# A change to a kernel

A Trainium2 kernel in Tile. Each change is traced through the code before it is run; then its result is given, and at the end why.

## The inputs

From the reference program:

~~~python
D_MODEL = 1024
BATCH = 1
SEQ = 256
DEPTH = 1
CTX_LEN = 256
GRID_W = 64
NORM_EPS = 1e-6
CHUNK = 64
N_BRANCHES = 3
NEG_BIG = -1e30
TINY = 1e-20
S5_GROUPS = 16
S5_GROUP_CH = 16
S5_WIDTH = S5_GROUPS * S5_GROUP_CH
S5_STATE = 64
S5_DT_MIN = 1e-3
S5_DT_MAX = 1e-1
GLA_HEADS = 4
GLA_DK = 64
GLA_DV = 128
GLA_KW = GLA_HEADS * GLA_DK
GLA_VW = GLA_HEADS * GLA_DV
GLA_GATE_RANK = 16
GLA_GATE_NORM = 16.0
HGRN_HEADS = 4
HGRN_EXPAND = 64
HGRN_DV = 64
HGRN_KW = HGRN_HEADS * HGRN_EXPAND
HGRN_VW = HGRN_HEADS * HGRN_DV
N_EXPERTS = 16
N_EXPERT_GROUPS = 4
EXPERTS_PER_GROUP = N_EXPERTS // N_EXPERT_GROUPS
TOP_K = 2
EXPERT_FF = 512
IN_SPLITS = (S5_WIDTH, GLA_KW, GLA_KW, GLA_VW, GLA_VW, 2 * GLA_GATE_RANK, HGRN_KW, 2 * HGRN_KW, HGRN_VW, HGRN_VW, N_BRANCHES * D_MODEL)
IN_WIDTH = S5_WIDTH + 2 * GLA_KW + 2 * GLA_VW + 2 * GLA_GATE_RANK + 3 * HGRN_KW + 2 * HGRN_VW + N_BRANCHES * D_MODEL
kernel_name = 'hybrid_s5_gla_hgrn2_moe_dit'
~~~

## The kernel

This version passes the check below. Parts that the changes do not touch are left out, as marked.

~~~python
import math
from contextlib import ExitStack
import concourse.bass as bass
import concourse.tile as tile
from concourse import mybir
from concourse._compat import with_exitstack
F32 = mybir.dt.float32
F32R = mybir.dt.float32r
BF16 = mybir.dt.bfloat16
I32 = mybir.dt.int32
U32 = mybir.dt.uint32
U8 = mybir.dt.uint8
AF = mybir.ActivationFunctionType
OP = mybir.AluOpType
AX = mybir.AxisListType
PSUM = bass.MemoryType.PSUM
D = 1024
KD = D // 128
NT = 256
NX = 256
EPS = 1e-6
TINY = 1e-20
NEG = 1e30
NE = 16
CAP = 64
LV = (1, 2, 4, 8, 16, 32, 64)
C_S5, C_Q, C_K, C_V, C_R, C_CODE, C_QH, C_FH, C_IH, C_OH, C_G = (
    0, 256, 512, 768, 1280, 1792, 1824, 2080, 2592, 2848, 3104)
@with_exitstack
def tile_hybrid(ctx: ExitStack, tc: tile.TileContext, I, out, dbg=None):
    nc = tc.nc
    V, G, S, P = nc.vector, nc.gpsimd, nc.scalar, nc.tensor
    dbg = dbg or {}
    def pool(name, bufs=1, **kw):
        return tc.tile_pool(name=name, bufs=bufs, **kw)
    const = ctx.enter_context(pool("const"))
    psum = ctx.enter_context(pool("psum", bufs=8, space=PSUM))
    ring = ctx.enter_context(pool("ring", bufs=4))
    def bank(shape=(128, 512), dt=F32):
        return psum.tile(list(shape), dt, name="ps", tag="ps")
    def dump(name, ap):
        if name in dbg:
            nc.sync.dma_start(dbg[name], ap)
    def tt(out, a, b, op, eng=None):
        (eng or V).tensor_tensor(out=out, in0=a, in1=b, op=op)
    ident = const.tile([128, 128], F32)
    G.memset(ident, 0.0)
    G.affine_select(out=ident, in_=ident, pattern=[[-1, 128]], compare_op=OP.not_equal,
                    fill=1.0, base=0, channel_multiplier=1)
    idx = const.tile([128, 128], I32)
    G.iota(idx, pattern=[[1, 128]], base=0, channel_multiplier=0)
    idp = const.tile([128, 128], I32)
    G.iota(idp, pattern=[[0, 128]], base=0, channel_multiplier=1)
    xr = const.tile([128, 128], I32)
    tt(xr, idx, idp, OP.bitwise_xor)
    masks = const.tile([128, len(LV), 128], U8)
    ge = const.tile([128, 128], F32)
    for i, m in enumerate(LV):
        V.tensor_scalar(ge, xr, float(m), None, op0=OP.is_ge)
        V.scalar_tensor_tensor(masks[:, i, :], xr, float(2 * m), ge, op0=OP.is_lt, op1=OP.mult)
    zeros = const.tile([128, 256], F32)
    G.memset(zeros, 0.0)
    mhalf = const.tile([128, 8], F32)
    G.memset(mhalf, -0.5)
    headsel = const.tile([128, 2], F32)
# ... lines 66 to 72 left out
    rows = ep.tile([128, 128], F32)
    r0 = 0
    off = {}
    def add_rows(name, n):
        nonlocal r0
        ap = I[name]
        src = bass.AP(tensor=ap.tensor, offset=ap.offset, ap=[[128, n], [1, 128]])
        nc.scalar.dma_start(rows[r0:r0 + n, :], src)
        off[name] = r0
        r0 += n
# ... lines 83 to 86 left out
    ls = ep.tile([16, 2], F32)
# ... lines 88 to 90 left out
    vt = const.tile([128, 128], F32)
    V.tensor_copy(vt[:, 0:r0], vt_ps[:, 0:r0])
    def col(name, n=None):
        o = off[name]
        return vt[:, o:o + (n or 1)]
    xin = {}
    for part, nm in ((0, "ctx"), (1, "x")):
        for i in range(2):
            t = ep.tile([128, D], F32, name="xin", tag="xin", bufs=4)
            nc.sync.dma_start(t, I[nm][0, 128 * i:128 * i + 128, :])
            xin[part, i] = t
    def wload(src, shape):
        t = ring.tile([128, 2048], F32, name="w", tag="w")
        v = t
        if len(shape) == 2:
            v = t[:].rearrange("p (a b) -> p a b", a=shape[0])
        nc.sync.dma_start(v, src)
        return v
    w_mod = I["w_mod"][0]
    def load_wmod(g):
        return [wload(w_mod[128 * k:128 * k + 128, 2048 * g:2048 * g + 2048], (2048,)) for k in range(KD)]
    w_in = I["w_in"][0].rearrange("(k p) f -> p k f", p=128)
    def load_win(c0):
        return wload(w_in[:, :, c0:c0 + 256], (KD, 256))
    sgc = ep.tile([128, 16], F32)
    S.activation(sgc, vt[:, 0:16], AF.Sigmoid)
    sc = const.tile([128, KD, 32], F32)
    G.memset(sc, 0.0)
    tt(sc[:, :, 0:2].rearrange("p k r -> p r k"), vt[:, 0:16].rearrange("p (r k) -> p r k", r=2),
       sgc[:].rearrange("p (r k) -> p r k", r=2), OP.mult)
    mT = const.tile([128, 48, 2], F32)
    mrow = {}
    def modulation(g, wts, pool_, tag="mr"):
        ps = bank()
        for k in range(KD):
            for jj in range(4):
                P.matmul(ps[32 * jj:32 * jj + 32, :], sc[:, k, :], wts[k][:, 512 * jj:512 * jj + 512],
                         start=(k == 0), stop=(k == KD - 1))
        mr = pool_.tile([128, 512], F32, name="mr", tag=tag)
        S.activation(mr, ps, AF.Copy)
        mrow[g] = mr
        tp = bank()
        for i in range(4):
            P.transpose(tp[:, 128 * i:128 * i + 128], mr[:, 128 * i:128 * i + 128], ident)
        tt(mT[:, 16 * g:16 * g + 16, :].rearrange("p (j i) r -> p j i r", i=4),
           tp[:].rearrange("p (i j r) -> p j i r", i=4, j=4)[:, :, :, 0:2],
           vt[:, off["b_mod"] + 16 * g:off["b_mod"] + 16 * g + 16].rearrange("p (j i) -> p j i", i=4)
           [:, :, :, None].to_broadcast([128, 4, 4, 2]), OP.add)
    wm0 = load_wmod(0)
    lb = const.tile([128, 4], F32)
    hl = col("hgrn_lower", 2)
    hd = ep.tile([128, 2], F32)
    tt(hd, hl, hl, OP.subtract)
    he = ep.tile([128, 2], F32)
    S.activation(he, hd, AF.Exp)
    hr = ep.tile([128, 2], F32)
    V.reciprocal(hr, he)
    hp = ep.tile([128, 2], F32)
    tt(hp, he, hr, OP.mult)
    tt(lb[:, 0:2], hp, hp, OP.subtract)
    V.tensor_scalar(lb[:, 2:4], lb[:, 0:2], -1.0, 1.0, op0=OP.mult, op1=OP.add)
    dtr = tp_.tile([16, 128], F32)
# ... lines 153 to 155 left out
    sm = s5p.tile([128, 56, 16], F32)
    n_sm = [0]
    def small():
        n_sm[0] += 1
        return sm[:, n_sm[0] - 1, :]
# ... lines 161 to 166 left out
    MAGIC = 12582912.0
    C1, C2, C3 = 6.28125, 1.9350051879882812e-3, 3.0199160501e-7
    PI_C = 3.1415925
    def trig(dst, shift_turn, shift):
        kk, rr = small(), small()
        V.tensor_scalar(kk, th, 1.0 / (2 * math.pi), shift_turn, op0=OP.mult, op1=OP.add)
        V.tensor_scalar(kk, kk, MAGIC, None, op0=OP.add)
        V.tensor_scalar(kk, kk, -MAGIC, None, op0=OP.add)
        V.scalar_tensor_tensor(rr, kk, -C1, th, op0=OP.mult, op1=OP.add)
        V.scalar_tensor_tensor(rr, kk, -C2, rr, op0=OP.mult, op1=OP.add)
        V.scalar_tensor_tensor(rr, kk, -C3, rr, op0=OP.mult, op1=OP.add)
        if shift:
            V.tensor_scalar(rr, rr, shift, None, op0=OP.add)
        V.tensor_scalar(rr, rr, PI_C, -PI_C, op0=OP.min, op1=OP.max)
        S.activation(dst, rr, AF.Sin)
# ... lines 182 to 188 left out
    def cmul(or_, oi, xr_, xi, yr, yi, a, b, e1=None, e2=None):
        e1, e2 = e1 or V, e2 or V
        tt(a, xr_, yr, OP.mult, e1)
        tt(b, xi, yi, OP.mult, e1)
        tt(or_, a, b, OP.subtract, e1)
        tt(a, xr_, yi, OP.mult, e2)
        tt(b, xi, yr, OP.mult, e2)
        tt(oi, a, b, OP.add, e2)
# ... lines 197 to 218 left out
    b_nat = tp_.tile([128, 2, 8, 16], F32)
    c_ps = bank()
    for ri, (bn, cn) in enumerate((("s5_b_re", "s5_c_re"), ("s5_b_im", "s5_c_im"))):
        nc.scalar.dma_start(b_nat[:, ri], I[bn][0].rearrange("(a g) p h -> (g p) a h", g=2))
        c_nat = tp_.tile([16, 8, 128], F32, name="c_nat", tag="c_nat")
# ... lines 224 to 227 left out
    C = s5p.tile([128, 2, 8, 16], F32)
# ... lines 229 to 231 left out
    def dp(t):
        return t.rearrange("p (d a) -> p d a", d=2)[:, :, :, None].to_broadcast([128, 2, 8, 16])
    def bd(t):
        return t[:, None, :, :].to_broadcast([128, 2, 8, 16])
    w1 = tp_.tile([128, 2, 8, 16], F32)
    w2 = tp_.tile([128, 2, 8, 16], F32)
    w3 = tp_.tile([128, 2, 8, 16], F32)
    w4 = tp_.tile([128, 2, 8, 16], F32)
    bb = tp_.tile([128, 2, 2, 8, 16], F32)
# ... lines 241 to 246 left out
    def big():
        return s5p.tile([128, 2, 8, 2, 128], F32, name="big", tag="big", bufs=3)
# ... lines 249 to 252 left out
    def jg(t, d, ri, j, g):
        return t[64 * g:64 * g + 64, d, :, ri, 32 * j + 16 * g:32 * j + 16 * g + 16]
# ... lines 255 to 284 left out
    cpad = tp_.tile([128, 8, 2, 32], F32)
# ... lines 286 to 289 left out
    R = s5p.tile([128, 2, 16, 64], F32)
# ... lines 291 to 299 left out
    ra = tp_.tile([128, 16, 32], F32)
    rb_ = tp_.tile([128, 16, 32], F32)
# ... lines 302 to 314 left out
    cf = s5p.tile([128, 2, 8, 64], F32)
# ... lines 316 to 334 left out
    tT = s5p.tile([128, 8, 4, 32], F32)
    d0 = tp_.tile([32, 8, 32], F32)
    S.activation(d0, ev[96:128, 0], AF.Copy)
    tt(d0, d0, ev[0:32, 1], OP.add)
    for j in range(4):
        rj = slice(32 * j, 32 * j + 32)
        V.tensor_copy(tT[rj, :, j, :], d0)
        for i in range(4):
            if i > j:
                S.activation(tT[rj, :, i, :], ev[32 * (3 - (i - j)):32 * (3 - (i - j)) + 32, 0], AF.Copy)
            elif i < j:
                S.activation(tT[rj, :, i, :], ev[32 * (j - i):32 * (j - i) + 32, 1], AF.Copy)
    modulation(0, wm0, ep)
    gm = col("norm_mix_g", 8)
    Amix = const.tile([128, 2, 8], F32)
    for r in range(2):
        V.scalar_tensor_tensor(Amix[:, r], mT[:, 8:16, r], 1.0, gm, op0=OP.add, op1=OP.mult)
    def rstd_of(src, n, m, pool_, scr):
        ss = pool_.tile([128, m], F32, name="ss", tag="ss", bufs=2)
        for i in range(m):
            S.activation(scr, src(i), AF.Square, accum_out=ss[:, i:i + 1])
        t = pool_.tile([128, m], F32, name="sst", tag="sst", bufs=2)
        V.tensor_scalar(t, ss, 1.0 / n, EPS, op0=OP.mult, op1=OP.add)
        r = pool_.tile([128, m], F32, name="rs", tag="rs", bufs=2)
        tt(r, t, mhalf[:, 0:m], OP.pow, G)
        return r
    mid = ExitStack()
    up = mid.enter_context(pool("u"))
    uh = up.tile([128, KD, 512], F32R)
    ul = up.tile([128, KD, 512], F32R)
    for part in range(2):
        scr = ep.tile([128, D], F32, name="scr", tag="scr")
        rs = rstd_of(lambda i: xin[part, i], D, 2, const, scr)
        for i in range(2):
# ... lines 369 to 371 left out
            for q in range(2):
# ... lines 373 to 375 left out
                ut = ep.tile([128, 4, 128], F32, name="ut", tag="ut", bufs=2)
                r = 1 - part
                for k in range(4):
                    kk = q * 4 + k
                    V.tensor_scalar(ut[:, k, :], ps[:, 128 * k:128 * k + 128], Amix[:, r, kk:kk + 1],
                                    mT[:, kk, r:r + 1], op0=OP.mult, op1=OP.add)
                hs = uh[:, q * 4:q * 4 + 4, t0:t0 + 128]
                S.activation(hs, ut, AF.Copy)
                tt(ul[:, q * 4:q * 4 + 4, t0:t0 + 128], ut, hs.bitcast(F32), OP.subtract, G)
    setup.close()
    early.close()
    spp = mid.enter_context(pool("split"))
    def split(src, shape):
        h = spp.tile(list(shape), F32R, name="wh", tag="wh", bufs=2)
        S.activation(h, src, AF.Copy)
        l = spp.tile(list(shape), F32R, name="wl", tag="wl", bufs=2)
        tt(l, src, h[:].bitcast(F32), OP.subtract)
        return h, l
    def proj(wt, j, t0=0, t1=512):
        h, l = split(wt[:, :, 128 * j:128 * j + 128], (128, KD, 128))
        ps = bank()
        o = ps[:, 0:t1 - t0]
        for k in range(KD):
            P.matmul(o, h[:, k, :], uh[:, k, t0:t1], start=(k == 0), stop=False)
            P.matmul(o, h[:, k, :], ul[:, k, t0:t1], start=False, stop=False)
            P.matmul(o, l[:, k, :], uh[:, k, t0:t1], start=False, stop=(k == KD - 1))
        return o
    inp = mid.enter_context(pool("inp"))
    us = s5p.tile([128, 2, 512], F32)
    U = s5p.tile([128, 8, 128], F32)
    w = load_win(C_S5)
    for ct in range(2):
        ps = proj(w, ct)
        S.activation(us[:, ct, :], ps, AF.Copy)
        for j in range(4):
            for pl in range(4):
                (V if pl % 2 else G).tensor_copy(U[32 * j:32 * j + 32, ct * 4 + pl, :],
                                                 us[32 * pl:32 * pl + 32, ct, j::4])
    kg = inp.tile([128, 2, 512], F32)
    w = load_win(C_K)
    for a in range(2):
        S.activation(kg[:, a, :], proj(w, a), AF.Copy)
    wcode = ring.tile([128, 2048], F32, name="w", tag="w")[:, 0:256].rearrange("p (k f) -> p k f", k=KD)
    nc.sync.dma_start(wcode, w_in[:, :, C_CODE:C_CODE + 32])
    ps = bank()
    for k in range(KD):
        j = k % 4
        for z, u_ in enumerate((uh, ul)):
            P.matmul(ps[32 * j:32 * j + 32, :], wcode[:, k, :], u_[:, k, :].bitcast(F32),
                     start=(k < 4 and z == 0), stop=(k >= 4 and z == 1))
    codeT = inp.tile([128, 512], F32)
    V.tensor_copy(codeT, ps)
    gup = inp.tile([128, 512], F32)
    G.memset(gup, 0.0)
    for j in range(4):
        for d in range(2):
            nc.scalar.dma_start(gup[32 * j + 16 * d:32 * j + 16 * d + 16, 256 * d:256 * d + 256],
                                I["gla_gate_up"][0, d])
    vg = inp.tile([128, 4, 512], F32, name="vg", tag="vg")
    for half in range(2):
        w = load_win(C_V + 256 * half)
        pv = [bank() for _ in range(4)]
        for kq in range(2):
            h, l = split(w[:, 4 * kq:4 * kq + 4, :], (128, 4, 256))
            for i in range(4):
                ts = slice(128 * i, 128 * i + 128)
                for k in range(4):
                    kk = 4 * kq + k
                    o = pv[i][:, 0:256]
                    P.matmul(o, uh[:, kk, ts], h[:, k, :], start=(kk == 0), stop=False)
                    P.matmul(o, uh[:, kk, ts], l[:, k, :], start=False, stop=False)
                    P.matmul(o, ul[:, kk, ts], h[:, k, :], start=False, stop=(kk == 7))
        for i in range(4):
            S.activation(vg[:, i, 256 * half:256 * half + 256], pv[i][:, 0:256], AF.Copy)
    qg = inp.tile([128, 2, 256], F32)
    w = load_win(C_Q)
    for a in range(2):
        V.tensor_scalar(qg[:, a, :], proj(w, a, 256), 0.125, None, op0=OP.mult)
    qh = inp.tile([128, 2, 256], F32)
    w = load_win(C_QH)
    for a in range(2):
        ps = proj(w, a, 256)
        sg = inp.tile([128, 256], F32, name="sg", tag="sg", bufs=2)
        S.activation(sg, ps, AF.Sigmoid)
        tt(qh[:, a, :].rearrange("p (w r) -> p r w", r=4), ps.rearrange("p (r w) -> p r w", r=4),
           sg[:].rearrange("p (r w) -> p r w", r=4), OP.mult)
    w = load_win(C_IH)
    vh = inp.tile([128, 4, 256], F32, name="vh", tag="vh")
    for a in range(2):
        ihT = inp.tile([128, 512], F32, name="ihT", tag="ihT")
        ps = proj(w, a)
        S.activation(ihT[:, 0:256], ps[:, 0:256], AF.Copy)
        S.activation(ihT[:, 256:512].rearrange("p (w r) -> p r w", r=4),
                     ps[:, 256:512].rearrange("p (r w) -> p r w", r=4), AF.Copy)
        ps = bank()
        for i in range(4):
            P.transpose(ps[:, 128 * i:128 * i + 128], ihT[:, 128 * i:128 * i + 128], ident)
        V.tensor_copy(vh[:, :, 128 * a:128 * a + 128], ps[:].rearrange("p (i f) -> p i f", i=4))
    yh, yl = {}, {}
    def put_y(k, j, y, t):
        yh[k], yl[k] = t[:, j, 0, :], t[:, j, 1, :]
        S.activation(yh[k], y, AF.Copy)
        tt(yl[k], y, yh[k].bitcast(F32), OP.subtract)
    Y = big()
    Yv = Y[:].rearrange("p d a r q -> p (d a r q)").rearrange("p (d r t a c) -> p d r t a c", d=2, r=2, t=2, a=8)
    tmp = [s5p.tile([128, 4, 2, 64], F32, name=f"rt{i}") for i in range(4)]
# ... lines 482 to 502 left out
    X = Xb[:].rearrange("p d a r q -> p (d a r q)")[:, 0:2080].rearrange("p (d r a c) -> p d r a c", d=2, r=2, a=8)
    def rev(ap, n):
        return bass.AP(tensor=ap.tensor, offset=ap.offset + n - 1, ap=[list(ap.ap[0]), [-1, n]])
    def run_scan(d, ri, t):
        y = Yv[:, d, ri, t].rearrange("p a c -> p (a c)")
        c_ = cf[:, d].rearrange("p a c -> p (a c)")
        if d == 0:
            V.tensor_tensor_scan(y, c_, y, 0.0, OP.mult, OP.add)
        else:
            V.tensor_tensor_scan(rev(y, 512), rev(c_, 512), rev(y, 512), 0.0, OP.mult, OP.add)
    i1 = s5p.tile([128, 8], F32)
    i2 = s5p.tile([128, 8], F32)
    yi0 = s5p.tile([128, 2, 8], F32)
# ... lines 516 to 554 left out
    ys = s5p.tile([128, 2, 256], F32, name="ys", tag="rt0")
# ... lines 556 to 562 left out
    sq = s5p.tile([128, 2, 256], F32, name="sq", tag="rt1")
    S.activation(sq, ys, AF.Square)
    V.tensor_scalar(sq, sq, 0.044715, 1.0, op0=OP.mult, op1=OP.add)
    tt(sq, sq, ys, OP.mult)
    S.activation(sq, sq, AF.Sigmoid, scale=2.0 * math.sqrt(2.0 / math.pi))
    tt(ys, ys, sq, OP.mult)
    glw = s5p.tile([128, 2, 256], F32)
    nc.sync.dma_start(glw, I["s5_glu_w"][0].rearrange("(k p) f -> p k f", p=128))
    ysp = inp.tile([128, 2, 2, 256], F32R)
    for a in range(2):
        ps = bank()
        for k in range(2):
            P.matmul(ps[:, 0:256], glw[:, k, 128 * a:128 * a + 128], ys[:, k, :], start=(k == 0), stop=(k == 1))
        S.activation(sq[:, a, :], ps[:, 0:256], AF.Sigmoid,
                     bias=vt[:, off["s5_glu_b"] + a:off["s5_glu_b"] + a + 1])
        tt(sq[:, a, :], ys[:, a, :], sq[:, a, :], OP.mult)
        put_y(a, a, sq[:, a, :], ysp)
    dump("y_s5", sq)
    s5x.close()
    late = ctx.enter_context(pool("late", side="right"))
    xs = late.tile([128, 2, D], F32)
    nc.scalar.dma_start(xs, I["x"].rearrange("b (i p) d -> p (b i) d", p=128))
    sx = ExitStack()
    sp = sx.enter_context(pool("scan", side="right"))
    mg = sp.tile([128, 8, 256], F32)
    fg = sp.tile([128, 2, 2, 512], F32, name="fg", tag="fA")
    for d in range(2):
        for a in range(2):
# ... lines 591 to 593 left out
            zz = sp.tile([128, 512], F32, name="zz", tag="mxkc")
            V.tensor_scalar(zz, z, bcol, 0.0, op0=OP.add, op1=OP.min)
            ab = sp.tile([128, 512], F32, name="ab", tag="mxpp")
# ... lines 597 to 601 left out
    def mixer(nm, q, kk, ff, vv, dv, c_out, c_norm, y0, perm):
        nh = 4
        def T(shape, name, **kw):
            return sp.tile(list(shape), F32, name=nm + name, tag="mx" + name, **kw)
# ... lines 606 to 632 left out
        AT = T((128, 2, 4, 256), "at")
# ... lines 634 to 698 left out
        on = sp.tile([128, 2, 4 * dv], F32, name=nm + "on", tag="mxkt")
        scr = T((128, dv), "scr")
# ... lines 701 to 713 left out
        ysp_ = inp.tile([128, nf, 2, 256], F32R, name=nm + "ysp", tag="v" + nm)
        for b in range(nf // 2):
            w = load_win(c_out + 256 * b)
            for a in range(2):
                ft = 2 * b + a
                pj = proj(w, a, 256)
                sg = sp.tile([128, 256], F32, name="sgo", tag="sgo")
                S.activation(sg, pj, AF.Sigmoid)
                gs = sp.tile([128, 256], F32, name="gso", tag="gso")
# ... lines 723 to 726 left out
                yt = sp.tile([128, 256], F32, name="yt", tag="sgo")
# ... lines 728 to 738 left out
    fh = sp.tile([128, 2, 2, 512], F32)
    kh = sp.tile([128, 2, 2, 512], F32)
# ... lines 741 to 752 left out
    ngl = inp.tile([128, 2], F32)
# ... lines 754 to 758 left out
    w_br = {}
    def gates(b, dst):
        for dq in range(4):
            w = load_win(C_G + 1024 * b + 256 * dq)
            for a in range(2):
                dst(2 * dq + a, proj(w, a, 256))
    def branch(nm, k0, kn):
        kb = min(kn, 2)
        ws = []
# ... lines 768 to 770 left out
        for dt_ in range(8):
            h = spp.tile([128, kn, 128], F32R, name="wh", tag="wh", bufs=2)
            l = spp.tile([128, kn, 128], F32R, name="wl", tag="wl", bufs=2)
# ... lines 774 to 785 left out
    def gate_to(t):
        def f(i, ps):
            S.activation(t[:, i, :], ps, AF.Sigmoid)
        return f
# ... lines 790 to 793 left out
    def merge_b(i, ps):
        g_ = sp.tile([128, 256], F32, name="gt", tag="gt", bufs=2)
        S.activation(g_, ps, AF.Sigmoid)
        dt_, o = next(br_g)
        tt(g_, g_, o, OP.mult)
        tt(mg[:, dt_, :], mg[:, dt_, :], g_, OP.add, G)
    gates(1, merge_b)
    gate2 = sp.tile([128, 8, 256], F32, name="gate2", tag="fA")
    gates(2, gate_to(gate2))
    m_h = sp.tile([128, 8, 256], F32R, name="m_h", tag="mxat")
    m_l = sp.tile([128, 8, 256], F32R, name="m_l", tag="kh")
# ... lines 805 to 809 left out
    bc = late.tile([128, 4, 128], F32)
# ... lines 811 to 813 left out
    def bcast_row(src, pool_, name, tag=None):
        t = pool_.tile([128, D], F32, name=name, tag=tag or name)
        nc.scalar.dma_start(t, bass.AP(tensor=src.tensor, offset=src.offset, ap=[[0, 128], [1, D]]))
        return t
    m2 = bcast_row(I["b_mod"][0, 2 * D:3 * D], sp, "m2", "fh")
    rbb = const.tile([128, NE], F32)
    nc.scalar.dma_start(rbb, bass.AP(tensor=I["router_b"].tensor, offset=I["router_b"].offset, ap=[[0, 128], [1, NE]]))
    rw = const.tile([128, KD, NE], F32)
    nc.scalar.dma_start(rw, I["router_w"].rearrange("(k p) e -> p k e", p=128))
    def add_rows_b(g, dst, j0):
        for hf in range(2):
            ps = bank()
            P.matmul(ps, bc[:, j0 + hf, :], mrow[g], start=True, stop=True)
            tt(dst[:, 512 * hf:512 * hf + 512], dst[:, 512 * hf:512 * hf + 512], ps, OP.add)
# ... lines 828 to 830 left out
    Aff = const.tile([128, 8], F32)
# ... lines 832 to 834 left out
    for hf in range(2):
        for kq in range(2):
            w = wload(w_out[512 * kq:512 * kq + 512, 512 * hf:512 * hf + 512].rearrange("(k p) f -> p k f", p=128), (4, 512))
            for k2 in range(2):
                oh_, ol_ = split(w[:, 2 * k2:2 * k2 + 2, :], (128, 2, 512))
                for k in range(2):
                    kk = 4 * kq + 2 * k2 + k
                    for i in range(2):
# ... lines 843 to 847 left out
                        P.matmul(acc_o[i], m_l[:, kk, ts], oh_[:, k, :], start=False, stop=(kk == 7))
        fs = slice(512 * hf, 512 * hf + 512)
        for i in range(2):
            mt = sp.tile([128, 512], F32, name="mt", tag="mxkc")
            tt(mt, acc_o[i], m2[:, fs], OP.mult)
            tt(xs[:, i, fs], xs[:, i, fs], mt, OP.add)
    dump("h", xs)
    sx.close()
    mid.close()
    moe = ctx.enter_context(pool("moe"))
    ring2 = ctx.enter_context(pool("ring2", bufs=9, side="right"))
    zh = moe.tile([128, 2, D], F32R)
    zl = moe.tile([128, 2, D], F32R)
    vTt = moe.tile([128, KD, 256], F32, name="vTt", tag="tmp8")
    scr = moe.tile([128, D], F32, name="scr2", tag="scr2")
    rs = rstd_of(lambda i: xs[:, i, :], D, 2, const, scr)
    for i in range(2):
        zt = moe.tile([128, D], F32, name="zt", tag="zt", bufs=2)
        V.tensor_scalar(zt, xs[:, i, :], rs[:, i:i + 1], None, op0=OP.mult)
        for q in range(2):
            ps = bank()
            for k in range(4):
                P.transpose(ps[:, 128 * k:128 * k + 128], zt[:, (q * 4 + k) * 128:(q * 4 + k) * 128 + 128], ident)
            for k in range(4):
                kk = q * 4 + k
                V.tensor_scalar(vTt[:, kk, 128 * i:128 * i + 128], ps[:, 128 * k:128 * k + 128], Aff[:, kk:kk + 1],
                                mT[:, 24 + kk, 0:1], op0=OP.mult, op1=OP.add)
        S.activation(zh[:, i, :], zt, AF.Copy)
# ... lines 876 to 881 left out
    def rtile(shape, name, dt=F32):
        return rt.tile(list(shape), dt, name=name)
# ... lines 884 to 886 left out
    V.tensor_reduce(out=mx, in_=lg, op=OP.max, axis=AX.X)
    tt(lg, lg, mx[:, :, None].to_broadcast([128, 2, NE]), OP.subtract)
    S.activation(lg, lg, AF.Exp)
    V.tensor_reduce(out=mx, in_=lg, op=OP.add, axis=AX.X)
# ... lines 891 to 909 left out
    V.tensor_reduce(out=gx, in_=g1, op=OP.max, axis=AX.X)
# ... lines 911 to 916 left out
    V.tensor_reduce(out=gx, in_=g2, op=OP.min, axis=AX.X)
# ... lines 918 to 936 left out
    gates = rtile((128, 2, NE), "gates")
    tt(gates, probs, chosen, OP.mult)
    V.tensor_reduce(out=mx, in_=gates, op=OP.add, axis=AX.X)
# ... lines 940 to 957 left out
    cv_ = pps[:, 2, :].rearrange("p (a e) -> p a e", e=2)
    cf_ = rtile((128, NE), "cf_")
    V.tensor_copy(cf_, pps[:, 2, :])
    cv_ = cf_[:].rearrange("p (a e) -> p a e", e=2)
    tt(cnt, cv_[:, :, 0], cv_[:, :, 1], OP.max)
    m5 = bcast_row(I["b_mod"][0, 5 * D:6 * D], moe, "m5")
    fgn = bcast_row(I["final_norm_g"], moe, "fgn")
    add_rows_b(2, m5, 2)
    acc = moe.tile([128, 2, D], F32, name="acc")
    G.memset(acc, 0.0)
    nload = [0]
    def eload(src, shape):
        p_, n_ = (ring, 4) if nload[0] % 13 >= 9 else (ring2, 9)
        nload[0] += 1
        t = p_.tile([128, 2048], F32, name="w", tag="w")
        v = t[:].rearrange("p (a b) -> p a b", a=shape[0])
        nc.sync.dma_start(v, src)
        return v
    def expert_pass(pr_, wu, wd, j):
        def T(shape, name, dt=F32, bufs=1):
            return moe.tile(list(shape), dt, name=name, tag="x" + name, bufs=bufs)
        e0 = 2 * pr_
        pm = posm[:, :, e0:e0 + 2]
        if j:
            pj = T((128, 2, 2), "pj")
            V.tensor_scalar(pj, pm, float(-CAP * j), None, op0=OP.add)
            pm = pj[:]
        oh = T((128, 2, 128), "oh", F32R, 2)
        for i in range(2):
            tt(oh[:, i, :].rearrange("p (e s) -> p e s", e=2), iof[:, None, :].to_broadcast([128, 2, CAP]),
               pm[:, i, :, None].to_broadcast([128, 2, CAP]), OP.is_equal)
        xg = T((128, KD, 128), "xg", F32, 2)
        for q in range(2):
            ps = bank()
            for k in range(4):
                kk = 4 * q + k
                n = 0
                for i in range(2):
                    for z in (zh, zl):
                        P.matmul(ps[:, 128 * k:128 * k + 128], z[:, i, 128 * kk:128 * kk + 128], oh[:, i, :],
                                 start=(n == 0), stop=(n == 3))
                        n += 1
            for k in range(4):
                kk = 4 * q + k
                V.tensor_scalar(xg[:, kk, :], ps[:, 128 * k:128 * k + 128], Aff[:, kk:kk + 1], mT[:, 24 + kk, 0:1],
                                op0=OP.mult, op1=OP.add)
        tp = bank()
        for i in range(2):
            P.transpose(tp[:, 128 * i:128 * i + 128], oh[:, i, :].bitcast(F32), ident)
        gp = bank((128, NE))
        for i in range(2):
            P.matmul(gp, oh[:, i, :].bitcast(F32), gates[:, i, :], start=(i == 0), stop=(i == 1))
        ohT = T((128, 256), "ohT", F32R, 2)
        S.activation(ohT, tp[:, 0:256], AF.Copy)
        gsl = T((128, 1), "gsl", F32, 2)
        for e in range(2):
            V.tensor_copy(gsl[64 * e:64 * e + 64, :], gp[64 * e:64 * e + 64, e0 + e:e0 + e + 1])
        pg, pu = bank(), bank()
        for k in range(KD):
            for e in range(2):
                w_ = wu[e][k // 2]
                es = slice(64 * e, 64 * e + 64)
                P.matmul(pg[es, :], xg[:, k, es], w_[:, k % 2, 0:512], start=(k == 0), stop=(k == KD - 1))
            for e in range(2):
                w_ = wu[e][k // 2]
                es = slice(64 * e, 64 * e + 64)
                P.matmul(pu[es, :], xg[:, k, es], w_[:, k % 2, 512:1024], start=(k == 0), stop=(k == KD - 1))
        hid = T((128, 512), "hid", F32, 2)
        S.activation(hid, pg, AF.Silu)
        tt(hid, hid, pu, OP.mult)
        tp = bank()
        for k in range(4):
            P.transpose(tp[:, 128 * k:128 * k + 128], hid[:, 128 * k:128 * k + 128], ident)
        hT = T((128, 4, 128), "hT", F32, 2)
        S.activation(hT[:].rearrange("p k s -> p (k s)"), tp, AF.Copy)
        for hf in range(2):
            py = bank()
            fs = slice(512 * hf, 512 * hf + 512)
            for k in range(4):
                for e in range(2):
                    es = slice(64 * e, 64 * e + 64)
                    P.matmul(py[es, :], hT[:, k, es], wd[e][k // 2][:, k % 2, fs], start=(k == 0), stop=(k == 3))
            y_h = T((128, 512), "y_h", F32R, 2)
            S.activation(y_h, py, AF.Copy, scale=gsl)
            y_l = T((128, 512), "y_l", F32R, 2)
            V.scalar_tensor_tensor(y_l, py, gsl, y_h[:].bitcast(F32), op0=OP.mult, op1=OP.subtract)
            for i in range(2):
                po = bank()
                P.matmul(po, ohT[:, 128 * i:128 * i + 128], y_h, start=True, stop=False)
                P.matmul(po, ohT[:, 128 * i:128 * i + 128], y_l, start=False, stop=True)
                tt(acc[:, i, fs], acc[:, i, fs], po, OP.add)
    for pr_ in range(8):
        wu, wd = [], []
        for e in range(2):
            src = I["moe_w_up"][0, 2 * pr_ + e].rearrange("(k p) f -> p k f", p=128)
            wu.append([eload(src[:, 2 * b:2 * b + 2, :], (2, 1024)) for b in range(4)])
        for e in range(2):
            src = I["moe_w_down"][0, 2 * pr_ + e].rearrange("(k p) f -> p k f", p=128)
            wd.append([eload(src[:, 2 * b:2 * b + 2, :], (2, 1024)) for b in range(2)])
        expert_pass(pr_, wu, wd, 0)
        rv = nc.values_load(cnt[0:1, pr_:pr_ + 1], min_val=0, max_val=256)
        def more(j):
            if j * CAP >= NT:
                return
            with tc.If(rv > j * CAP):
                expert_pass(pr_, wu, wd, j)
                more(j + 1)
        more(1)
    dump("moe", acc)
    for i in range(2):
        tt(acc[:, i, :], acc[:, i, :], m5, OP.mult)
        tt(acc[:, i, :], acc[:, i, :], xs[:, i, :], OP.add)
        rs = rstd_of(lambda _: acc[:, i, :], D, 1, const, scr)
        V.scalar_tensor_tensor(acc[:, i, :], acc[:, i, :], rs, fgn, op0=OP.mult, op1=OP.mult)
        nc.sync.dma_start(out[0, 128 * i:128 * i + 128, :], acc[:, i, :])
_INS = ['x', 'c', 'ctx', 'c_ctx', 'w_mod', 'b_mod', 'norm_mix_g', 'norm_ffn_g', 'w_in',
        's5_lam_re', 's5_lam_im', 's5_log_step', 's5_b_re', 's5_b_im', 's5_c_re', 's5_c_im',
        's5_d', 's5_glu_w', 's5_glu_b', 'gla_gate_up', 'gla_gate_b', 'gla_norm_g',
        'hgrn_lower', 'hgrn_norm_g', 'w_branch_s5', 'w_branch_gla', 'w_branch_hgrn', 'w_out',
        'router_w', 'router_b', 'moe_w_up', 'moe_w_down', 'final_norm_g']
def kernel(**inputs):
# ... lines 1079 to 1083 left out
    for name in _INS:
        a = _np.ascontiguousarray(inputs[name])
        arrays[f"in_{name}"] = a
        args[name] = nc.dram_tensor(f"in_{name}", a.shape, mybir.dt.from_np(a.dtype), kind="ExternalInput").ap()
    out = nc.dram_tensor("out_0", (1, NT, D), F32, kind="ExternalOutput").ap()
# ... lines 1089 to 1093 left out
~~~

## The check

Each version is built for the chip and then run in the instruction-level simulator with its race detector on. The run must end, and the outputs must be finite and agree with the reference within bounds. A version can fail by a data race, a semaphore race, a deadlock, NaN or inf, wrong values, a read of memory that it has not written, or a refusal by the build. The simulator fills memory that was never written with NaN and refuses most reads of bytes that still belong to an earlier tile. Tile gives a tile its slot at its first write; tiles of one tag take their slots in the order in which the code first writes them, while other ready work may be reordered; a deadlock over slots is found when the kernel is built.

## Change 1, to the kernel above

~~~diff
--- before.py
+++ after.py
@@ -21,6 +21,7 @@
 EPS = 1e-6
 TINY = 1e-20
 NEG = 1e30
+HP = 4000
 NE = 16
 CAP = 64
 LV = (1, 2, 4, 8, 16, 32, 64)
@@ -32,12 +33,12 @@
     V, G, S, P = nc.vector, nc.gpsimd, nc.scalar, nc.tensor
     dbg = dbg or {}
     def pool(name, bufs=1, **kw):
-        return tc.tile_pool(name=name, bufs=bufs, **kw)
+        return tc.tile_pool(name=name, bufs=bufs, reuse_waits="tile", **kw)
     const = ctx.enter_context(pool("const"))
     psum = ctx.enter_context(pool("psum", bufs=8, space=PSUM))
     ring = ctx.enter_context(pool("ring", bufs=4))
-    def bank(shape=(128, 512), dt=F32):
-        return psum.tile(list(shape), dt, name="ps", tag="ps")
+    def bank(shape=(128, 512), dt=F32, tag="ps"):
+        return psum.tile(list(shape), dt, name="ps", tag=tag, bufs=3 if tag == "pj" else 5)
     def dump(name, ap):
         if name in dbg:
             nc.sync.dma_start(dbg[name], ap)
@@ -112,6 +113,8 @@
     w_in = I["w_in"][0].rearrange("(k p) f -> p k f", p=128)
     def load_win(c0):
         return wload(w_in[:, :, c0:c0 + 256], (KD, 256))
+    hp0 = ExitStack()
+    hp0.enter_context(tc.high_priority(offset=HP))
     sgc = ep.tile([128, 16], F32)
     S.activation(sgc, vt[:, 0:16], AF.Sigmoid)
     sc = const.tile([128, KD, 32], F32)
@@ -137,6 +140,7 @@
            vt[:, off["b_mod"] + 16 * g:off["b_mod"] + 16 * g + 16].rearrange("p (j i) -> p j i", i=4)
            [:, :, :, None].to_broadcast([128, 4, 4, 2]), OP.add)
     wm0 = load_wmod(0)
+    hp0.close()
     lb = const.tile([128, 4], F32)
     hl = col("hgrn_lower", 2)
     hd = ep.tile([128, 2], F32)
@@ -344,6 +348,8 @@
                 S.activation(tT[rj, :, i, :], ev[32 * (3 - (i - j)):32 * (3 - (i - j)) + 32, 0], AF.Copy)
             elif i < j:
                 S.activation(tT[rj, :, i, :], ev[32 * (j - i):32 * (j - i) + 32, 1], AF.Copy)
+    hp = ExitStack()
+    hp.enter_context(tc.high_priority(offset=HP))
     modulation(0, wm0, ep)
     gm = col("norm_mix_g", 8)
     Amix = const.tile([128, 2, 8], F32)
@@ -382,18 +388,20 @@
                 hs = uh[:, q * 4:q * 4 + 4, t0:t0 + 128]
                 S.activation(hs, ut, AF.Copy)
                 tt(ul[:, q * 4:q * 4 + 4, t0:t0 + 128], ut, hs.bitcast(F32), OP.subtract, G)
+    hp.close()
     setup.close()
     early.close()
     spp = mid.enter_context(pool("split"))
     def split(src, shape):
-        h = spp.tile(list(shape), F32R, name="wh", tag="wh", bufs=2)
-        S.activation(h, src, AF.Copy)
-        l = spp.tile(list(shape), F32R, name="wl", tag="wl", bufs=2)
-        tt(l, src, h[:].bitcast(F32), OP.subtract)
+        with tc.high_priority(offset=HP):
+            h = spp.tile(list(shape), F32R, name="wh", tag="wh", bufs=2)
+            S.activation(h, src, AF.Copy)
+            l = spp.tile(list(shape), F32R, name="wl", tag="wl", bufs=2)
+            tt(l, src, h[:].bitcast(F32), OP.subtract)
         return h, l
     def proj(wt, j, t0=0, t1=512):
         h, l = split(wt[:, :, 128 * j:128 * j + 128], (128, KD, 128))
-        ps = bank()
+        ps = bank(tag="pj")
         o = ps[:, 0:t1 - t0]
         for k in range(KD):
             P.matmul(o, h[:, k, :], uh[:, k, t0:t1], start=(k == 0), stop=False)
@@ -411,66 +419,6 @@
             for pl in range(4):
                 (V if pl % 2 else G).tensor_copy(U[32 * j:32 * j + 32, ct * 4 + pl, :],
                                                  us[32 * pl:32 * pl + 32, ct, j::4])
-    kg = inp.tile([128, 2, 512], F32)
-    w = load_win(C_K)
-    for a in range(2):
-        S.activation(kg[:, a, :], proj(w, a), AF.Copy)
-    wcode = ring.tile([128, 2048], F32, name="w", tag="w")[:, 0:256].rearrange("p (k f) -> p k f", k=KD)
-    nc.sync.dma_start(wcode, w_in[:, :, C_CODE:C_CODE + 32])
-    ps = bank()
-    for k in range(KD):
-        j = k % 4
-        for z, u_ in enumerate((uh, ul)):
-            P.matmul(ps[32 * j:32 * j + 32, :], wcode[:, k, :], u_[:, k, :].bitcast(F32),
-                     start=(k < 4 and z == 0), stop=(k >= 4 and z == 1))
-    codeT = inp.tile([128, 512], F32)
-    V.tensor_copy(codeT, ps)
-    gup = inp.tile([128, 512], F32)
-    G.memset(gup, 0.0)
-    for j in range(4):
-        for d in range(2):
-            nc.scalar.dma_start(gup[32 * j + 16 * d:32 * j + 16 * d + 16, 256 * d:256 * d + 256],
-                                I["gla_gate_up"][0, d])
-    vg = inp.tile([128, 4, 512], F32, name="vg", tag="vg")
-    for half in range(2):
-        w = load_win(C_V + 256 * half)
-        pv = [bank() for _ in range(4)]
-        for kq in range(2):
-            h, l = split(w[:, 4 * kq:4 * kq + 4, :], (128, 4, 256))
-            for i in range(4):
-                ts = slice(128 * i, 128 * i + 128)
-                for k in range(4):
-                    kk = 4 * kq + k
-                    o = pv[i][:, 0:256]
-                    P.matmul(o, uh[:, kk, ts], h[:, k, :], start=(kk == 0), stop=False)
-                    P.matmul(o, uh[:, kk, ts], l[:, k, :], start=False, stop=False)
-                    P.matmul(o, ul[:, kk, ts], h[:, k, :], start=False, stop=(kk == 7))
-        for i in range(4):
-            S.activation(vg[:, i, 256 * half:256 * half + 256], pv[i][:, 0:256], AF.Copy)
-    qg = inp.tile([128, 2, 256], F32)
-    w = load_win(C_Q)
-    for a in range(2):
-        V.tensor_scalar(qg[:, a, :], proj(w, a, 256), 0.125, None, op0=OP.mult)
-    qh = inp.tile([128, 2, 256], F32)
-    w = load_win(C_QH)
-    for a in range(2):
-        ps = proj(w, a, 256)
-        sg = inp.tile([128, 256], F32, name="sg", tag="sg", bufs=2)
-        S.activation(sg, ps, AF.Sigmoid)
-        tt(qh[:, a, :].rearrange("p (w r) -> p r w", r=4), ps.rearrange("p (r w) -> p r w", r=4),
-           sg[:].rearrange("p (r w) -> p r w", r=4), OP.mult)
-    w = load_win(C_IH)
-    vh = inp.tile([128, 4, 256], F32, name="vh", tag="vh")
-    for a in range(2):
-        ihT = inp.tile([128, 512], F32, name="ihT", tag="ihT")
-        ps = proj(w, a)
-        S.activation(ihT[:, 0:256], ps[:, 0:256], AF.Copy)
-        S.activation(ihT[:, 256:512].rearrange("p (w r) -> p r w", r=4),
-                     ps[:, 256:512].rearrange("p (r w) -> p r w", r=4), AF.Copy)
-        ps = bank()
-        for i in range(4):
-            P.transpose(ps[:, 128 * i:128 * i + 128], ihT[:, 128 * i:128 * i + 128], ident)
-        V.tensor_copy(vh[:, :, 128 * a:128 * a + 128], ps[:].rearrange("p (i f) -> p i f", i=4))
     yh, yl = {}, {}
     def put_y(k, j, y, t):
         yh[k], yl[k] = t[:, j, 0, :], t[:, j, 1, :]
@@ -578,6 +526,61 @@
         tt(sq[:, a, :], ys[:, a, :], sq[:, a, :], OP.mult)
         put_y(a, a, sq[:, a, :], ysp)
     dump("y_s5", sq)
+    kg = inp.tile([128, 2, 512], F32)
+    w = load_win(C_K)
+    for a in range(2):
+        S.activation(kg[:, a, :], proj(w, a), AF.Copy)
+    wcode = ring.tile([128, 2048], F32, name="w", tag="w")[:, 0:256].rearrange("p (k f) -> p k f", k=KD)
+    nc.sync.dma_start(wcode, w_in[:, :, C_CODE:C_CODE + 32])
+    ps = bank()
+    for k in range(KD):
+        j = k % 4
+        for z, u_ in enumerate((uh, ul)):
+            P.matmul(ps[32 * j:32 * j + 32, :], wcode[:, k, :], u_[:, k, :].bitcast(F32),
+                     start=(k < 4 and z == 0), stop=(k >= 4 and z == 1))
+    codeT = inp.tile([128, 512], F32)
+    V.tensor_copy(codeT, ps)
+    gup = inp.tile([128, 512], F32)
+    G.memset(gup, 0.0)
+    for j in range(4):
+        for d in range(2):
+            nc.scalar.dma_start(gup[32 * j + 16 * d:32 * j + 16 * d + 16, 256 * d:256 * d + 256],
+                                I["gla_gate_up"][0, d])
+    vg = inp.tile([128, 4, 512], F32, name="vg", tag="vg")
+    for half in range(2):
+        w = load_win(C_V + 256 * half)
+        for a in range(2):
+            vT_ = inp.tile([128, 512], F32, name="ihT", tag="ihT")
+            S.activation(vT_, proj(w, a), AF.Copy)
+            ps = bank()
+            for i in range(4):
+                P.transpose(ps[:, 128 * i:128 * i + 128], vT_[:, 128 * i:128 * i + 128], ident)
+            c0 = 256 * half + 128 * a
+            V.tensor_copy(vg[:, :, c0:c0 + 128], ps[:].rearrange("p (i f) -> p i f", i=4))
+    qg = inp.tile([128, 2, 256], F32)
+    w = load_win(C_Q)
+    for a in range(2):
+        V.tensor_scalar(qg[:, a, :], proj(w, a, 256), 0.125, None, op0=OP.mult)
+    qh = inp.tile([128, 2, 256], F32)
+    w = load_win(C_QH)
+    for a in range(2):
+        ps = proj(w, a, 256)
+        sg = inp.tile([128, 256], F32, name="sg", tag="sg", bufs=2)
+        S.activation(sg, ps, AF.Sigmoid)
+        tt(qh[:, a, :].rearrange("p (w r) -> p r w", r=4), ps.rearrange("p (r w) -> p r w", r=4),
+           sg[:].rearrange("p (r w) -> p r w", r=4), OP.mult)
+    w = load_win(C_IH)
+    vh = inp.tile([128, 4, 256], F32, name="vh", tag="vh")
+    for a in range(2):
+        ihT = inp.tile([128, 512], F32, name="ihT", tag="ihT")
+        ps = proj(w, a)
+        S.activation(ihT[:, 0:256], ps[:, 0:256], AF.Copy)
+        S.activation(ihT[:, 256:512].rearrange("p (w r) -> p r w", r=4),
+                     ps[:, 256:512].rearrange("p (r w) -> p r w", r=4), AF.Copy)
+        ps = bank()
+        for i in range(4):
+            P.transpose(ps[:, 128 * i:128 * i + 128], ihT[:, 128 * i:128 * i + 128], ident)
+        V.tensor_copy(vh[:, :, 128 * a:128 * a + 128], ps[:].rearrange("p (i f) -> p i f", i=4))
     s5x.close()
     late = ctx.enter_context(pool("late", side="right"))
     xs = late.tile([128, 2, D], F32)
@@ -855,14 +858,14 @@
     sx.close()
     mid.close()
     moe = ctx.enter_context(pool("moe"))
-    ring2 = ctx.enter_context(pool("ring2", bufs=9, side="right"))
-    zh = moe.tile([128, 2, D], F32R)
-    zl = moe.tile([128, 2, D], F32R)
+    ring2 = ctx.enter_context(pool("ring2", bufs=12, side="right"))
+    zh = moe.tile([128, 2, D], F32R, name="zh", tag="zh")
+    zl = moe.tile([128, 2, D], F32R, name="zl", tag="zl")
     vTt = moe.tile([128, KD, 256], F32, name="vTt", tag="tmp8")
-    scr = moe.tile([128, D], F32, name="scr2", tag="scr2")
+    scr = moe.tile([128, D], F32, name="scr2", tag="xxg", bufs=2)
     rs = rstd_of(lambda i: xs[:, i, :], D, 2, const, scr)
     for i in range(2):
-        zt = moe.tile([128, D], F32, name="zt", tag="zt", bufs=2)
+        zt = moe.tile([128, D], F32, name="zt", tag="xxg", bufs=2)
         V.tensor_scalar(zt, xs[:, i, :], rs[:, i:i + 1], None, op0=OP.mult)
         for q in range(2):
             ps = bank()
@@ -960,33 +963,31 @@
     V.tensor_copy(cf_, pps[:, 2, :])
     cv_ = cf_[:].rearrange("p (a e) -> p a e", e=2)
     tt(cnt, cv_[:, :, 0], cv_[:, :, 1], OP.max)
-    m5 = bcast_row(I["b_mod"][0, 5 * D:6 * D], moe, "m5")
-    fgn = bcast_row(I["final_norm_g"], moe, "fgn")
-    add_rows_b(2, m5, 2)
-    acc = moe.tile([128, 2, D], F32, name="acc")
+    acc = moe.tile([128, 2, D], F32, name="acc", tag="tmp8")
     G.memset(acc, 0.0)
     nload = [0]
     def eload(src, shape):
-        p_, n_ = (ring, 4) if nload[0] % 13 >= 9 else (ring2, 9)
+        p_, n_ = (ring, 4) if nload[0] % 16 >= 12 else (ring2, 12)
         nload[0] += 1
         t = p_.tile([128, 2048], F32, name="w", tag="w")
         v = t[:].rearrange("p (a b) -> p a b", a=shape[0])
         nc.sync.dma_start(v, src)
         return v
-    def expert_pass(pr_, wu, wd, j):
-        def T(shape, name, dt=F32, bufs=1):
-            return moe.tile(list(shape), dt, name=name, tag="x" + name, bufs=bufs)
+    def T(shape, name, dt=F32, bufs=2, o=""):
+        return moe.tile(list(shape), dt, name=name, tag="x" + name, bufs=bufs)
+    def gather(pr_, j):
+        o = "o" if j else ""
         e0 = 2 * pr_
         pm = posm[:, :, e0:e0 + 2]
         if j:
-            pj = T((128, 2, 2), "pj")
+            pj = T((128, 2, 2), "pj", o=o)
             V.tensor_scalar(pj, pm, float(-CAP * j), None, op0=OP.add)
             pm = pj[:]
-        oh = T((128, 2, 128), "oh", F32R, 2)
+        oh = T((128, 2, 128), "oh", F32R, o=o)
         for i in range(2):
             tt(oh[:, i, :].rearrange("p (e s) -> p e s", e=2), iof[:, None, :].to_broadcast([128, 2, CAP]),
                pm[:, i, :, None].to_broadcast([128, 2, CAP]), OP.is_equal)
-        xg = T((128, KD, 128), "xg", F32, 2)
+        xg = T((128, KD, 128), "xg", F32, o=o)
         for q in range(2):
             ps = bank()
             for k in range(4):
@@ -999,71 +1000,114 @@
                         n += 1
             for k in range(4):
                 kk = 4 * q + k
-                V.tensor_scalar(xg[:, kk, :], ps[:, 128 * k:128 * k + 128], Aff[:, kk:kk + 1], mT[:, 24 + kk, 0:1],
-                                op0=OP.mult, op1=OP.add)
+                if k % 2:
+                    S.activation(xg[:, kk, :], ps[:, 128 * k:128 * k + 128], AF.Identity, scale=Aff[:, kk:kk + 1],
+                                 bias=mT[:, 24 + kk, 0:1])
+                else:
+                    V.tensor_scalar(xg[:, kk, :], ps[:, 128 * k:128 * k + 128], Aff[:, kk:kk + 1],
+                                    mT[:, 24 + kk, 0:1], op0=OP.mult, op1=OP.add)
         tp = bank()
         for i in range(2):
             P.transpose(tp[:, 128 * i:128 * i + 128], oh[:, i, :].bitcast(F32), ident)
-        gp = bank((128, NE))
         for i in range(2):
-            P.matmul(gp, oh[:, i, :].bitcast(F32), gates[:, i, :], start=(i == 0), stop=(i == 1))
-        ohT = T((128, 256), "ohT", F32R, 2)
+            P.matmul(tp[:, 256:256 + NE], oh[:, i, :].bitcast(F32), gates[:, i, :], start=(i == 0), stop=(i == 1))
+        ohT = T((128, 256), "ohT", F32R, o=o)
         S.activation(ohT, tp[:, 0:256], AF.Copy)
-        gsl = T((128, 1), "gsl", F32, 2)
+        gsl = T((128, 1), "gsl", F32, o=o)
         for e in range(2):
-            V.tensor_copy(gsl[64 * e:64 * e + 64, :], gp[64 * e:64 * e + 64, e0 + e:e0 + e + 1])
-        pg, pu = bank(), bank()
-        for k in range(KD):
-            for e in range(2):
-                w_ = wu[e][k // 2]
-                es = slice(64 * e, 64 * e + 64)
-                P.matmul(pg[es, :], xg[:, k, es], w_[:, k % 2, 0:512], start=(k == 0), stop=(k == KD - 1))
-            for e in range(2):
-                w_ = wu[e][k // 2]
-                es = slice(64 * e, 64 * e + 64)
-                P.matmul(pu[es, :], xg[:, k, es], w_[:, k % 2, 512:1024], start=(k == 0), stop=(k == KD - 1))
-        hid = T((128, 512), "hid", F32, 2)
+            V.tensor_copy(gsl[64 * e:64 * e + 64, :], tp[64 * e:64 * e + 64, 256 + e0 + e:257 + e0 + e])
+        return xg, ohT, gsl
+    def up_part(wu, xg, pg, pu, ks):
+        for k in ks:
+            for pp_, c0 in ((pg, 0), (pu, 512)):
+                for e in range(2):
+                    es = slice(64 * e, 64 * e + 64)
+                    P.matmul(pp_[es, :], xg[:, k, es], wu[e][k // 2][:, k % 2, c0:c0 + 512],
+                             start=(k == 0), stop=(k == KD - 1))
+    def down_part(pg, pu, wd, gsl, between=None, o=""):
+        hid = T((128, 512), "hid", F32, o=o)
         S.activation(hid, pg, AF.Silu)
         tt(hid, hid, pu, OP.mult)
+        nxt = between() if between else None
         tp = bank()
         for k in range(4):
             P.transpose(tp[:, 128 * k:128 * k + 128], hid[:, 128 * k:128 * k + 128], ident)
-        hT = T((128, 4, 128), "hT", F32, 2)
-        S.activation(hT[:].rearrange("p k s -> p (k s)"), tp, AF.Copy)
+        hT = T((128, 4, 128), "hT", F32, o=o)
+        S.activation(hT[:, 0:2].rearrange("p k s -> p (k s)"), tp[:, 0:256], AF.Copy)
+        V.tensor_copy(hT[:, 2:4].rearrange("p k s -> p (k s)"), tp[:, 256:512])
+        ys_ = []
         for hf in range(2):
             py = bank()
-            fs = slice(512 * hf, 512 * hf + 512)
             for k in range(4):
                 for e in range(2):
                     es = slice(64 * e, 64 * e + 64)
-                    P.matmul(py[es, :], hT[:, k, es], wd[e][k // 2][:, k % 2, fs], start=(k == 0), stop=(k == 3))
-            y_h = T((128, 512), "y_h", F32R, 2)
+                    P.matmul(py[es, :], hT[:, k, es], wd[e][k // 2][:, k % 2, 512 * hf:512 * hf + 512],
+                             start=(k == 0), stop=(k == 3))
+            y_h = T((128, 512), "y_h", F32R, o=o)
             S.activation(y_h, py, AF.Copy, scale=gsl)
-            y_l = T((128, 512), "y_l", F32R, 2)
+            y_l = T((128, 512), "y_l", F32R, o=o)
             V.scalar_tensor_tensor(y_l, py, gsl, y_h[:].bitcast(F32), op0=OP.mult, op1=OP.subtract)
-            for i in range(2):
-                po = bank()
-                P.matmul(po, ohT[:, 128 * i:128 * i + 128], y_h, start=True, stop=False)
-                P.matmul(po, ohT[:, 128 * i:128 * i + 128], y_l, start=False, stop=True)
-                tt(acc[:, i, fs], acc[:, i, fs], po, OP.add)
+            ys_.append((y_h, y_l))
+            if o:
+                scatter_half(hf, y_h, y_l)
+        return ys_, nxt
+    cur_ohT = [None]
+    def scatter_half(hf, y_h, y_l):
+        fs = slice(512 * hf, 512 * hf + 512)
+        for i in range(2):
+            po = bank()
+            P.matmul(po, cur_ohT[0][:, 128 * i:128 * i + 128], y_h, start=True, stop=False)
+            P.matmul(po, cur_ohT[0][:, 128 * i:128 * i + 128], y_l, start=False, stop=True)
+            tt(acc[:, i, fs], acc[:, i, fs], po, OP.add)
+    def units(nm, n, pr_):
+        ws = [[None] * n, [None] * n]
+        for b in range(n):
+            for e in range(2):
+                src = I[nm][0, 2 * pr_ + e].rearrange("(k p) f -> p k f", p=128)
+                ws[e][b] = eload(src[:, 2 * b:2 * b + 2, :], (2, 1024))
+        return ws
+    def load_pair(pr_):
+        return units("moe_w_up", 4, pr_), units("moe_w_down", 2, pr_)
+    ctx.enter_context(tc.manual_schedule())
+    W = load_pair(0)
+    g_cur = gather(0, 0)
+    pend = None
     for pr_ in range(8):
-        wu, wd = [], []
-        for e in range(2):
-            src = I["moe_w_up"][0, 2 * pr_ + e].rearrange("(k p) f -> p k f", p=128)
-            wu.append([eload(src[:, 2 * b:2 * b + 2, :], (2, 1024)) for b in range(4)])
-        for e in range(2):
-            src = I["moe_w_down"][0, 2 * pr_ + e].rearrange("(k p) f -> p k f", p=128)
-            wd.append([eload(src[:, 2 * b:2 * b + 2, :], (2, 1024)) for b in range(2)])
-        expert_pass(pr_, wu, wd, 0)
+        wu, wd = W
         rv = nc.values_load(cnt[0:1, pr_:pr_ + 1], min_val=0, max_val=256)
         def more(j):
             if j * CAP >= NT:
                 return
             with tc.If(rv > j * CAP):
-                expert_pass(pr_, wu, wd, j)
+                xg, ohT, gsl = gather(pr_, j)
+                cur_ohT[0] = ohT
+                pg, pu = bank(), bank()
+                up_part(wu, xg, pg, pu, range(KD))
+                down_part(pg, pu, wd, gsl, o="o")
                 more(j + 1)
+        xg, ohT, gsl = g_cur
+        pg, pu = bank(tag="pj"), bank(tag="pj")
+        up_part(wu, xg, pg, pu, range(2))
+        if pend:
+            ys_, cur_ohT[0] = pend
+            for hf in range(2):
+                scatter_half(hf, *ys_[hf])
+        g_save = (xg, ohT, gsl, pg, pu)
         more(1)
+        xg, ohT, gsl, pg, pu = g_save
+        up_part(wu, xg, pg, pu, range(2, KD))
+        if pr_ < 7:
+            W = load_pair(pr_ + 1)
+        ys_, g_cur = down_part(pg, pu, wd, gsl, (lambda: gather(pr_ + 1, 0)) if pr_ < 7 else None)
+        pend = (ys_, ohT)
+    ys_, cur_ohT[0] = pend
+    for hf in range(2):
+        scatter_half(hf, *ys_[hf])
     dump("moe", acc)
+    m5 = bcast_row(I["b_mod"][0, 5 * D:6 * D], moe, "m5", "zh")
+    fgn = bcast_row(I["final_norm_g"], moe, "fgn", "zl")
+    add_rows_b(2, m5, 2)
+    scr = moe.tile([128, D], F32, name="scr3", tag="xxg", bufs=2)
     for i in range(2):
         tt(acc[:, i, :], acc[:, i, :], m5, OP.mult)
         tt(acc[:, i, :], acc[:, i, :], xs[:, i, :], OP.add)
~~~

### Trace

1. Hunks in order.
 - `HP = 4000`, a priority offset.
 - `pool` passes `reuse_waits="tile"` to every pool. `bank` gains a tag: "pj" with 3 buffers, "ps" with 5.
 - `hp0`, `hp` and `split` raise priorities; `proj` writes tag "pj".
 - The kg, code, gup, vg, qg, qh and vh block moves behind the S5 output. vg is now made by `proj` plus transposes through tag "ihT".
 - MoE space: `ring2` 9 to 12, `zh`/`zl` tagged, `scr`/`zt` on "xxg", `acc` on "tmp8", `m5`/`fgn` later on "zh"/"zl".
 - `expert_pass` is split into gather, up, down and scatter, pipelined over pairs under `manual_schedule`. `eload` has period 16.

2. PSUM total: 3 + 5 = 8 banks of 2 KiB, which is all of PSUM. The old `pv` held four banks at once and is gone. Printed "ps" users before the MoE hold one or two. The branch and mixer are partly left out, so their peak on "ps" is not judged.

3. Could a raised priority make a first write overtake within a tag? `load_wmod(0)` makes eight tiles on the four-slot `ring`; `modulation(0, wm0, ep)` reads them with k outermost. Tile 4 takes a slot after tile 0's four matmuls. Tiles of a tag are first written in code order, so priority cannot swap them. `split` writes `wh`, then `wl`, two slots each, and each is read by the matmuls that follow. Nothing there holds a third one.

4. The moved block: does anything read its tiles earlier? Printed S5 lines between read `cf`, `Y`, `ys`, `sq`, `glw`, `ysp` and `vt`; lines 482 to 562 are partly left out. The block reads `uh`, `ul`, `w_in`, `I["gla_gate_up"]` and `ident`, all alive until `mid.close()`. The first printed consumers, in the scan pool, come after `s5x.close()`, still behind the block.

5. vg values. `proj(w, a)` gives 128 features by 512 tokens. Transposing block i gives tokens by features, and `vg[:, :, c0:c0 + 128]` takes `(i f)` with c0 = 0, 128, 256, 384. All 512 columns of the four blocks are written. The three split products are the same as before. "ihT" has one slot: four `vT_`, then two `ihT`, each released by its four transposes. The PE reads `vT_` after the Scalar write through Tile's tracking.

6. MoE space in KiB per partition. Added: ring2 3 x 8 = 24. Removed: old scr2 4, zt 8, m5 and fgn 8, acc 8, together 28. `xg` was already two slots of 4, and `scr`/`zt` are 1024 floats, so they fit. `vTt` is 8 x 256 floats = 8 KiB and `acc` 2 x 1024 floats = 8 KiB. The second `pj` slot is tiny. Net the space shrinks.

7. Tag reuse in time. `G.memset(acc, 0.0)` waits for the readers of `vTt`, the router matmuls, which come before it. `m5` on "zh" is first written by a DMA after the last gather of pair 7, the last reader of `zh`. `add_rows_b(2, m5, 2)` reads `bc` and `mrow[2]`, as it did earlier within the same lifetime. `scr3` on "xxg" comes after pair 7's `xg` is consumed.

8. Weight slots under program order: could a load wait for a release emitted later? There are 16 slots, and load n follows load n-16. Pair 0 uses loads 0..11, all ring2. Pair 1 uses 12..23: 12..15 in ring, 16..23 reuse 0..7, pair 0's up weights. `load_pair(pr_ + 1)` stands after `up_part(wu, xg, pg, pu, range(2, KD))`, so those have been read; pair 0's down weights 8..11 stay. Pair 2 uses 24..35: 24..27 reuse 8..11 (pair 0's down), 28..31 reuse 12..15, 32..35 reuse 16..19, pair 1's up. In general pair p+1 reuses 12p-4..12p+7: the previous pair's down and the current up weights. Pair 7 (loads 84..95) reuses 68..79, and pair 6's up loads are 72..79. Every release is emitted before the load.

9. Weight indexing: `units` fills `ws[e][b]`, and `up_part` reads `wu[e][k // 2][:, k % 2, ...]`. For down, n = 2 and k = 0..3 give b = 0, 1. These agree.

10. Overflow passes share tags with the saved pair, because `T` ignores `o`: `tag="x" + name, bufs=bufs`. Does that deadlock? At `more(1)`, `g_save` holds one `xg`, one `ohT`, one `gsl`. The pending pair's `ohT` and y tiles were consumed by `scatter_half` just before, so a second slot is free. j = 1 takes it, and its scatter ends inside `down_part` since `o` is "o". j = 2 then needs a slot while `g_save` still holds its own. Under a strict rotation it would get the saved slot, whose readers come after the Ifs, and program order would hang. The Tile description says slots come from the free pool on release, so j = 2 and j = 3 take j = 1's slot. With a free pool this closes; it is the narrowest point.

11. The other tags of that loop. `gather(pr_ + 1, 0)` runs as `between` while the current `ohT`, `gsl` and `hid` live: two `ohT`, two `gsl`, one `hid`. Current `xg` has been read out by then. Two `y_h` and two `y_l` stay pending and are consumed after the next `range(2)` of `up_part`, before any new one. `pg`, `pu` take 2 of 3 "pj" banks; the overflow pass uses 2 "ps" banks plus one or two at a time, within 5.

12. Does an accumulation split around the Ifs survive? `pg` starts at k = 0, 1 and goes on at k = 2..7. The Trainium skill's PSUM page says `first_mm` clears bits in its own bank only; the passes between write other banks, and both bank tiles stay live. The two experts lie on partitions 0..63 and 64..127, different quadrants.

13. The merged `tp` bank: fp32 transposes write 0:256, then `tp[:, 256:256 + NE]` is written with start at i = 0. That clears bits but not data, and nothing adds to columns 0:256 later. `gsl` reads `256 + e0 + e`, inside 256..271.

14. Scalar and Vector now share a bank: `hT` halves from `tp`, alternating `xg` chunks from `ps`, and `ohT` and `gsl` from the merged `tp`. The PSUM page counts read against read as a collision. Tile's bank tracker serialises any same-bank pair of engines within a tensor, so these are ordered. `AF.Identity` with `scale=Aff[...]` and `bias=mT[...]` computes scale * in + bias with per-partition columns, the same formula as the Vector form.

15. `cur_ohT` follow-through: the pending scatter sets it to the previous `ohT`, an overflow pass sets its own, and `pend = (ys_, ohT)` uses the one restored from `g_save`. Pair 7 is scattered after the loop, before `acc` is multiplied by `m5`. All passes are added once.

16. Weighing. No certain fault was found. The riskiest new access is the overflow pass's `xg`/`ohT` beside `g_save`, closed by slots coming from the free pool after the pending `scatter_half`. Behind it stand `reuse_waits="tile"`, whose effect no printed line shows, and five "ps" banks in the unseen branch and mixer. The forecast is a pass, with a slot deadlock as the likeliest alternative.

Verdict before the run: it passes the check (chance of passing: 70 in 100).

### Result

The version deadlocked.

~~~text
DeadlockException: Deadlock detected!
Tile xg_4217 (needed by I-4211, BassTileConditionalBlock from kernel.py::1081) is waiting for a slot of tag 'xxg' of pool 'moe' (bufs=2); only 1 of that tag's slots is held (by xg_4134), but this control-flow block can't start until as many are free as its body uses.
If the tiles on a line above must be live at the same time, raise bufs= for their tag or give some of them another tag.
  line 1133, in kernel: with tile.TileContext(nc) as tc:
~~~

## Trying a fix

The block I-4211 wants tag 'xxg' (bufs=2) for xg_4217, while xg_4134 holds one slot. Step 10 saw the shared tag but let j = 1 take the free slot. The message sets a stricter rule: the whole block waits at its entry for as many slots as its body uses. The nested passes j = 1, 2, 3 write three `xg`, evidently counted as two here. The saved `xg` is read by `range(2, KD)` after `more(1)`, so it cannot go first. The changed `T` ignores `o`; `ohT` and `gsl` have the same clash. These three need overflow tags. Other T tiles are free at the If. The main `xg` needs one slot, since `gather(pr_ + 1, 0)` follows its last matmul, so its second can become the overflow slot.

~~~diff
--- before.py
+++ after.py
@@ -863,8 +863,8 @@
     zl = moe.tile([128, 2, D], F32R, name="zl", tag="zl")
     vTt = moe.tile([128, KD, 256], F32, name="vTt", tag="tmp8")
-    scr = moe.tile([128, D], F32, name="scr2", tag="xxg", bufs=2)
+    scr = moe.tile([128, D], F32, name="scr2", tag="xxg", bufs=1)
     rs = rstd_of(lambda i: xs[:, i, :], D, 2, const, scr)
     for i in range(2):
-        zt = moe.tile([128, D], F32, name="zt", tag="xxg", bufs=2)
+        zt = moe.tile([128, D], F32, name="zt", tag="xxgo", bufs=1)
         V.tensor_scalar(zt, xs[:, i, :], rs[:, i:i + 1], None, op0=OP.mult)
         for q in range(2):
@@ -988,5 +988,5 @@
             tt(oh[:, i, :].rearrange("p (e s) -> p e s", e=2), iof[:, None, :].to_broadcast([128, 2, CAP]),
                pm[:, i, :, None].to_broadcast([128, 2, CAP]), OP.is_equal)
-        xg = T((128, KD, 128), "xg", F32, o=o)
+        xg = T((128, KD, 128), "xg" + o, F32, 1)
         for q in range(2):
             ps = bank()
@@ -1012,7 +1012,7 @@
         for i in range(2):
             P.matmul(tp[:, 256:256 + NE], oh[:, i, :].bitcast(F32), gates[:, i, :], start=(i == 0), stop=(i == 1))
-        ohT = T((128, 256), "ohT", F32R, o=o)
+        ohT = T((128, 256), "ohT" + o, F32R, 1 if o else 2)
         S.activation(ohT, tp[:, 0:256], AF.Copy)
-        gsl = T((128, 1), "gsl", F32, o=o)
+        gsl = T((128, 1), "gsl" + o, F32, 1 if o else 2)
         for e in range(2):
             V.tensor_copy(gsl[64 * e:64 * e + 64, :], tp[64 * e:64 * e + 64, 256 + e0 + e:257 + e0 + e])
@@ -1108,5 +1108,5 @@
     fgn = bcast_row(I["final_norm_g"], moe, "fgn", "zl")
     add_rows_b(2, m5, 2)
-    scr = moe.tile([128, D], F32, name="scr3", tag="xxg", bufs=2)
+    scr = moe.tile([128, D], F32, name="scr3", tag="xxg", bufs=1)
     for i in range(2):
         tt(acc[:, i, :], acc[:, i, :], m5, OP.mult)
~~~

At the If, `xg`, `ohT` and `gsl` of the saved pair sit on tags that the body never takes. One overflow slot should serve three nested passes, as the old `pj` with bufs=1 did. `xg` keeps 8 KiB in total; `ohT` adds 1 KiB and `gsl` a padded column, within the 4 KiB that step 6 leaves. The two `zt` now share one slot in turn. Left-out uses of `zt` and a fault hidden by the deadlock remain the risks; a pass is likelier. Chance of passing: 74 in 100.

The patched version passed the check.

The message names only `xg`, and the run shows that the wait is gone once the held `xg`, `ohT` and `gsl` lie on tags apart from the body's. Separate tags are one cure and not the only one, so "These three need overflow tags" says too much: the message also offers a larger `bufs=`. The patch cures the fault and keeps the pipelining; it gives up the overlap of the two `zt`, which now share one slot. Which of the three splits the check needs was not tested alone. `T` still ignores `o`, a trap for any further tile held across the If. The patched version was not run on a chip.

## Why change 1 failed

The deciding rule comes from the message: a Tile `If` can't start until, per tag, as many slots are free as its body newly takes by first writes, nested Ifs included. Under `manual_schedule()` the reads that would free a held slot cannot be moved in front of the block, so the wait closes on itself.

In the original kernel `expert_pass(pr_, wu, wd, 0)` finished with its `xg`, `ohT` and `gsl` before the If, so no slot of those tags was held across it.

On a chip. The build stops while the instructions are being ordered, so no program exists and nothing reaches a chip.

The trace in hindsight. Step 10 asked the right question and closed it wrongly. It relied on "j = 2 and j = 3 take j = 1's slot" alone, and did not test which rule held for a block's start.

What shows the clash, once that rule is known: `tag="x" + name, bufs=bufs` with `o` unused, `more(j + 1)` inside the `tc.If`, and the saved `xg` still read after `more(1)`.

Step 11 counted "ps" banks the same way, per pass and not per block. At the block no printed "ps" tile is still pending, since the scatters come before it, so that count does no damage. Step 16 repeated the false closing of step 10. It did name a slot deadlock as the likeliest alternative, but set it below a pass. The patched version passed without any change to `reuse_waits="tile"` or to the five "ps" banks, the two other worries of step 16.

To carry over. When a tile is kept live across a Tile `If`, by a manual schedule or by its data, count per tag the slots free at the block's start against what its whole body newly takes by first writes, nested Ifs included, and not one pass at a time. The slots used are not the tiles written: the patched body writes three overflow `xg` in turn on a tag with one slot, and that passes because the slot is free when the block starts.
